# A change to a kernel

A Trainium2 kernel in raw Bass. Each change is traced through the code before it is run; then its result is given, and at the end why.

## The inputs

From the reference program:

~~~python
D_MODEL = 1024
BATCH = 1
SEQ = 512
DEPTH = 1
DEC_BATCH = 8
DEC_SEQ = 1
PAST_LEN = 4096
PAGE_SIZE = 128
CHUNK = 128
A_HEADS = 8
A_HEAD_DIM = D_MODEL // A_HEADS
A_WIDTH = A_HEADS * A_HEAD_DIM
B_HEAD_DIM = 64
B_HEADS = D_MODEL // B_HEAD_DIM
B_WIDTH = B_HEADS * B_HEAD_DIM
W_LORA = 64
A_LORA = 64
G_LORA = 128
SHIFT_WIDTH = 3 * B_WIDTH + W_LORA + A_LORA + G_LORA
OFF_U = 0
OFF_V = A_WIDTH
OFF_SHIFT = 2 * A_WIDTH
OFF_GATE_A = OFF_SHIFT + SHIFT_WIDTH
OFF_GATE_B = OFF_GATE_A + D_MODEL
IN_COLS = OFF_GATE_B + D_MODEL
N_GROUPS = 4
EXPERTS_PER_GROUP = 8
N_EXPERTS = N_GROUPS * EXPERTS_PER_GROUP
TOP_K = 2
D_EXPERT = 256
RMS_EPS = 1e-6
LN_EPS = 1e-5
GN_EPS = 64e-5
kernel_name = 'hybrid_sgu_rwkv7_hmoe_step'
~~~

The reference program's inputs, by name, type and shape:

~~~text
x_prompt: float32 [1, 512, 1024]
x_sample: float32 [8, 1, 1024]
state_wkv: float32 [1, 8, 16, 64, 64]
state_shift: float32 [1, 8, 3328]
norm_mix_w: float32 [1, 1024]
w_in: float32 [1, 1024, 7424]
sgu_ln_w: float32 [1, 8, 128]
sgu_ln_b: float32 [1, 8, 128]
sgu_w_s: float32 [1, 8, 128, 128]
sgu_b: float32 [1, 8, 128]
rwkv_mu: float32 [1, 3328]
w_lora_up: float32 [1, 64, 1024]
w_bias: float32 [1, 1024]
a_lora_up: float32 [1, 64, 1024]
a_bias: float32 [1, 1024]
g_lora_up: float32 [1, 128, 1024]
k_k: float32 [1, 1024]
k_a: float32 [1, 1024]
r_k: float32 [1, 16, 64]
lnx_w: float32 [1, 16, 64]
lnx_b: float32 [1, 16, 64]
proj_a: float32 [1, 1024, 1024]
proj_b: float32 [1, 1024, 1024]
w_out: float32 [1, 1024, 1024]
norm_ffn_w: float32 [1, 1024]
router_group: float32 [1, 1024, 4]
router_group_bias: float32 [1, 4]
router_expert: float32 [1, 1024, 32]
router_expert_bias: float32 [1, 32]
moe_w_gate: float32 [1, 32, 1024, 256]
moe_w_up: float32 [1, 32, 1024, 256]
moe_w_down: float32 [1, 32, 256, 1024]
norm_final_w: float32 [1024]
~~~

## The kernel

This version passes the check below. Parts that the changes do not touch are left out, as marked.

~~~python
import math
from collections import namedtuple
from contextlib import ExitStack
import concourse.bass as bass
from concourse import mybir
F32 = mybir.dt.float32
I32 = mybir.dt.int32
ALU = mybir.AluOpType
ACT = mybir.ActivationFunctionType
AX = mybir.AxisListType
P = 128
D = 1024
NK = D // P
TP = 512
# ... lines 15 to 18 left out
HD = 64
NP = D // P
CH = 64
NC = TP // CH
G = 2
GP = NP // G
# ... lines 25 to 54 left out
    def __init__(self, eng, sem, base=0):
        self.eng, self.sem, self.n, self.base = eng, sem, 0, base
# ... lines 57 to 70 left out
        step.did(eng.scalar_tensor_tensor(out=t, in0=t, scalar=-0.5, in1=x, op0=ALU.mult, op1=ALU.mult))
        step.wait()
        step.did(eng.scalar_tensor_tensor(out=y, in0=t, scalar=1.5, in1=y, op0=ALU.add, op1=ALU.mult))
# ... lines 74 to 92 left out
def constants(eng, m, step, s_ident, wide):
    def select(view, op, base, pattern, cm, fill):
        step.wait()
        step.did(eng.affine_select(out=view, in_=view, compare_op=op, fill=fill, base=base,
                                   pattern=pattern, channel_multiplier=cm))
    step.did(eng.memset(m.ident[:, :], 0.0))
# ... lines 99 to 103 left out
    select(m.ident[:, :], ALU.not_equal, 0, [[-1, P]], 1, 1.0)
# ... lines 105 to 123 left out
    for half in range(2):
        own = slice(HD * half, HD * (half + 1))
        step.did(eng.tensor_copy(m.levels[own, :, :], wide[own, :, own]))
        step.did(eng.tensor_copy(m.ident2[own, :], m.ident[own, own]))
# ... lines 128 to 132 left out
    step.did(eng.scalar_tensor_tensor(out=out, in0=diff[:, :], scalar=mu, in1=cols[:, 1:T + 1],
                                      op0=ALU.mult, op1=ALU.add))
    step.wait()
def first_rows(eng, m, pair, own, sem):
    other = slice(HD, P) if own.start == 0 else slice(0, HD)
    which = own.start // HD
    first = m.cum[own, pair, 0:CH]
    then = m.cum[own, pair, 1:CH + 1]
    eng.tensor_tensor(m.bk[own, pair, own], m.br[own, pair, 0:CH], m.pi[own, pair, :], ALU.mult).then_inc(sem, 1)
    eng.tensor_tensor(m.bk[own, pair, other], m.k[own, pair, 0:CH], m.pi[own, pair, :], ALU.mult).then_inc(sem, 1)
    eng.tensor_tensor(m.L[own, pair, which, 0:CH], m.kk[own, pair, 0:CH], first, ALU.mult).then_inc(sem, 1)
    eng.tensor_tensor(m.L[own, pair, which, CH:P], m.r[own, pair, 0:CH], then, ALU.mult).then_inc(sem, 1)
# ... lines 145 to 187 left out
def product(eng, bank, w, x, first=True, last=True):
# ... lines 189 to 194 left out
def rkv_blocks(m, w, s):
# ... lines 196 to 202 left out
    elif s % 2 == 0:
# ... lines 204 to 208 left out
def phase_inputs(nc, m, a):
    ctx, sb, ps, sem = open_phase(nc)
    with ctx:
# ... lines 212 to 214 left out
        before = [sb(f"rk_before{e}", [P, T]) for e in range(2)]
        tw = sb("rk_tw", [P, T])
        ta = [sb(f"rk_ta{e}", [P, T]) for e in range(2)]
        carry = sb("rk_carry", [P, NC, CH + 1])
# ... lines 219 to 245 left out
        lo, hi = slice(0, HD), slice(HD, P)
# ... lines 247 to 251 left out
        s_vec, s_sq, s_ms, s_rstd, s_scaled, s_xt, s_xe, s_zero, s_table, s_vt, s_ve, s_shift, s_ident, s_const = \
            (sem("t_" + n) for n in ("vec", "sq", "ms", "rstd", "scaled", "xt", "xe", "zero", "table", "vt", "ve", "shift",
                                     "ident", "const"))
# ... lines 255 to 270 left out
        def _(eng):
# ... lines 272 to 289 left out
            def rows_of_pair(p):
                eng.wait_ge(s_ex, p + 1)
                eng.wait_ge(s_norm_used, p + 1)
                if p < NP - 1:
                    first_rows(eng, m, p, lo, s_first)
                first_rows(eng, m, p, hi, s_first)
# ... lines 296 to 340 left out
        def _(eng):
            def turn_x(at, j):
# ... lines 343 to 347 left out
                for h in range(2):
                    if at >= 2:
                        eng.wait_ge(s_xe, 2 * (at - 2) + h + 1)
                    for k in range(4):
                        kk = 4 * h + k
                        last = eng.transpose(psx[2 * (at % 2) + h][:, k * n:(k + 1) * n], x_tile[j][:, kk * P:(kk + 1) * P],
                                             m.ident[0:n, 0:n])
# ... lines 355 to 357 left out
            eng.transpose(psv[:, 0:NVEC], rows[0:NVEC, :], m.ident[0:NVEC, 0:NVEC]).then_inc(s_vt, 1)
            eng.wait_ge(s_shift, 16)
            for n in range(2):
                last = eng.transpose(pst[:, n * SHIFT_ROWS:(n + 1) * SHIFT_ROWS], shift_rows[:, n, :],
                                     m.ident[0:SHIFT_ROWS, 0:SHIFT_ROWS])
# ... lines 363 to 365 left out
            for n in range(2):
# ... lines 367 to 375 left out
                if n == 0:
                    eng.wait_ge(s_wm, 1)
                    for h in range(NP):
                        last = eng.transpose(psw[:, h // 4, (h % 4) * P:(h % 4 + 1) * P], ws[:, h, :], m.ident[:, :])
# ... lines 380 to 383 left out
            def low_rank(p):
# ... lines 385 to 390 left out
                for half in range(2):
                    at = slice(half * TH, (half + 1) * TH)
                    zw = eng.matmul(psz[:, half, 0:TH], lw[lo, e, :], m.lora_in[lo, at], start=True, stop=True)
                    za = eng.matmul(pss[:, half, 0:TH], lw[hi, e, :], m.lora_in[hi, at], start=True, stop=True)
                zw.then_inc(s_zw, 1)
                za.then_inc(s_za, 1)
            def head_sums(p):
# ... lines 398 to 403 left out
                for half in range(2):
                    at = slice(half * TH, (half + 1) * TH)
                    for own, other in ((lo, hi), (hi, lo)):
                        ss = eng.matmul(pss[own, half, 0:TH], m.ones[own, 0:HD], m.bonus[own, p, at], start=True, stop=True)
                        bo = eng.matmul(psz[own, half, 0:TH], m.ones[other, 0:HD], m.v[other, p, at], start=True, stop=True)
# ... lines 409 to 447 left out
        def _(eng):
            eng.wait_ge(s_zero, 1)
# ... lines 450 to 463 left out
            for j in range(2, NT):
                eng.activation(x_tile[j], x_tile[j], ACT.Copy, scale=rstd[:, j:j + 1]).then_inc(s_scaled_late, 1)
            def turned(s):
# ... lines 467 to 469 left out
                eng.activation(cols[s % 2][0][:, late], bank_x[:, 0:TH], ACT.Copy).then_inc(s_t1, 1)
            for n in range(2):
                eng.wait_ge(s_lp, n + 1)
                eng.activation(split(xcols[:, n, 1:T + 1]), halves(psl[n]), ACT.Copy).then_inc(s_le, 1)
                if n:
                    turned(0)
                eng.wait_ge(s_xs, n + 1)
                if n == 0:
                    eng.activation(m.lora_in[0:HD, :], xs[0:HD, 0, :], ACT.Tanh).then_inc(s_lora, 1)
                    eng.activation(m.lora_in[HD:P, :], xs[HD:P, 0, :], ACT.Copy).then_inc(s_lora, 1)
# ... lines 480 to 492 left out
            def kept_sums(p):
                eng.wait_ge(s_bo, p + 1)
                eng.activation(split(ta[p % 2][:, :]), halves(psz), ACT.Copy).then_inc(s_bo_read, 1)
# ... lines 496 to 521 left out
            def shifted(s, e):
# ... lines 523 to 529 left out
                eng.activation(m.shift_last[:, :, c], src[:, TP:T + 1], ACT.Copy)
                eng.activation(before[e][:, TP:T], prev[:, c, :], ACT.Copy)
                eng.activation(before[e][:, 1:TP], src[:, 1:TP], ACT.Copy, scale=mu).then_inc(s_before, 1)
            def first_block(s):
                eng.wait_ge(s_prod, 7 * s + 3)
                eng.activation(cols[s % 2][0][:, early], bank_x[:, 0:TH], ACT.Copy).then_inc(s_xf, 1)
            for i in range(NP // 2):
                p, s = 2 * i, 3 * i
                if i:
                    turned(s)
# ... lines 540 to 549 left out
                turned(s + 1)
# ... lines 551 to 555 left out
                turned(s + 2)
# ... lines 557 to 571 left out
        def _(eng):
# ... lines 573 to 585 left out
            eng.memset(ms[:, :], 1.0).then_inc(s_zero, 1)
# ... lines 587 to 686 left out
            def products(p):
                eng.wait_ge(s_mixed, 2 * (p // 2 * 3 + 1) + p % 2 + 1)
                step.wait()
                for own, other in ((lo, hi), (hi, lo)):
                    last = eng.scalar_tensor_tensor(out=m.v[other, p, :], in0=m.r[own, p, :], scalar=vec(m, "r_k")[own, p:p + 1],
                                                    in1=m.k[own, p, :], op0=ALU.mult, op1=ALU.mult)
# ... lines 693 to 759 left out
            values(p + 1)
            eng.wait_ge(s_ex, NP)
            eng.wait_ge(s_norm_used, NP)
            first_rows(eng, m, NP - 1, lo, s_first)
            bonus(p + 1)
def load_uv(eng, m, a, slot, h):
    for n, off in enumerate((OFF_V, 0)):
        eng.dma_start(m.w_uv[:, slot, n], w_cols(a["w_in"], slice(h * P + off, h * P + off + P))).then_inc(m.s_uv[slot], 16)
def phase_chunks(nc, m, a):
    ctx, sb, ps, sem = open_phase(nc)
    with ctx:
        pi, L, bk = m.pi, m.L, m.bk
        bkt = sb("ck_bkt", [P, NP, P])
        wv = sb("ck_wv", [P, NP, 2, HD])
        mbs = [sb(f"ck_mb{n}", [P, NP, P]) for n in range(2)]
        nb = sb("ck_nb", [P, NP, CH])
        X = sb("ck_X", [P, NP, CH])
        Z = sb("ck_Z", [P, NP, CH])
        V = sb("ck_V", [P, NP, CH])
        rh = sb("ck_rh", [P, NP, HD])
        st = sb("ck_st", [P, NP, HD])
        sh = m.lora_in[0:3 * NSH, 0:3 * P].rearrange("r (n c) -> r n c", n=3)
        sto = m.kk_flat[0:HD, 0:NP * P].rearrange("i (n c) -> i n c", c=P)
        bank = [[m.psv[:, 0], m.psv[:, 1], ps("ck_b02", [P, 512]), ps("ck_b03", [P, 512])],
                [ps(f"ck_b1{n}", [P, 512]) for n in range(4)]]
        s_step, s_zero, s_px, s_pi, s_ar, s_bk, s_fin, s_sto, s_out = \
            (sem("k_" + n) for n in ("step", "zero", "px", "pi", "ar", "bk", "fin", "sto", "out"))
        s_lw, s_sv, s_sh, s_sv_e, s_sh_e, s_t2 = (sem("k_" + n) for n in ("lw", "sv", "sh", "sv_e", "sh_e", "t2"))
        first_v, first_u = m.w_uv[:, 0, 0], m.w_uv[:, 0, 1]
        def pair_sems(name):
            return [sem(f"k_{name}{g}") for g in range(G)]
        s_eo, s_tk, s_tb, s_zt, s_w, s_x, s_z, s_rhs, s_ry, s_u, s_y, s_s = \
            (pair_sems(n) for n in ("eo", "tk", "tb", "zt", "w", "x", "z", "rhs", "ry", "u", "y", "s"))
        s_mb, s_lk, s_nb, s_bkt, s_v_e, s_x1, s_z1, s_w_e, s_x_e, s_z_e, s_rh_e, s_u_e, s_y_e, s_st, s_s0 = \
            (pair_sems(n) for n in ("mb", "lk", "nb", "bkt", "v_e", "x1", "z1", "w_e", "x_e", "z_e", "rh_e", "u_e",
                                    "y_e", "st", "s0"))
        NL = len(LEVELS)
        block = ctx.enter_context(nc.Block())
        def grp(g):
            return slice(g * GP, (g + 1) * GP)
        def b4(ap):
            return ap[:, 0:GP * P].rearrange("p (n c) -> p n c", c=P)
        def b64(ap, at=0):
            return ap[:, at:at + GP * HD].rearrange("p (n c) -> p n c", c=HD)
        lo, hi = slice(0, HD), slice(HD, P)
        def heads(g):
            for n in range(GP):
                for own, other in ((lo, hi), (hi, lo)):
                    yield n, g * GP + n, own, other
        def tokens(c):
            return slice(c * CH, (c + 1) * CH)
        def running(c, first, last):
            return m.cum[:, :, c * (CH + 1) + first:c * (CH + 1) + last]
        def a_rows(eng, c, rows, which):
            eng.tensor_tensor(L[rows, :, which, 0:CH], m.kk[rows, :, tokens(c)], running(c, 0, CH)[rows], ALU.mult)\
               .then_inc(s_ar, 1)
        def r_rows(eng, c, rows, which):
            eng.tensor_tensor(L[rows, :, which, CH:P], m.r[rows, :, tokens(c)], running(c, 1, CH + 1)[rows], ALU.mult)\
               .then_inc(s_ar, 1)
        def b_k_rows(eng, c, rows):
            at = tokens(c)
            others = hi if rows == lo else lo
            eng.tensor_tensor(bk[rows, :, rows], m.br[rows, :, at], pi[rows, :, :], ALU.mult).then_inc(s_bk, 1)
            eng.tensor_tensor(bk[rows, :, others], m.k[rows, :, at], pi[rows, :, :], ALU.mult).then_inc(s_bk, 1)
        @block.tensor
        def _(eng):
            def scores(c, g):
                b = bank[g]
                if c:
                    eng.wait_ge(s_ar, c * 4)
                    eng.wait_ge(s_bk, c * 4)
                    eng.wait_ge(s_rh_e[g], 2 * c)
                    eng.wait_ge(s_w_e[g], c * NL)
                for n in range(GP):
                    p = g * GP + n
                    for rows, which in ((lo, 0), (hi, 1)):
                        eng.matmul(b4(b[0])[rows, n, :], bk[rows, p, rows], L[rows, p, which, :], start=True, stop=True)
                    for rows, others, which in ((lo, hi, 0), (hi, lo, 1)):
                        last = eng.matmul(b4(b[1])[others, n, :], bk[rows, p, others], L[rows, p, which, :],
                                          start=True, stop=True)
# ... lines 840 to 846 stand in the diff
            def turn_bk(c, g):
                b = bank[g]
                if c:
                    eng.wait_ge(s_st[g], c)
                elif g == 1:
                    eng.wait_ge(s_sh_e, 1)
                for n in range(GP):
                    p = g * GP + n
# ... lines 855 to 868 stand in the diff
                        eng.wait_ge(s_z1[g], c + 1)
                        eng.wait_ge(s_lk[g], 2 * c + 2)
                    else:
                        eng.wait_ge(s_z_e[g], c * (NL - 1) + lv)
                    for n, p, own, other in heads(g):
                        last = eng.matmul(b64(bank[g][1])[other if lv else own, n, :], nb[own, p, :], Z[own, p, :],
                                          start=True, stop=True)
                    last.then_inc(s_w[g], 1)
                for g in range(G):
                    if lv == 2:
                        old_rhs(c, g)
                    if lv == 3:
                        old_y(c, g)
                for g in range(G):
# ... lines 883 to 888 stand in the diff
                    for n, p, own, other in heads(g):
                        at = other if lv else own
                        if lv < NL - 1:
                            new_z = eng.matmul(b64(bank[g][2])[own, n, :], X[at, p, :], V[at, p, :], start=True, stop=True)
                        new_x = eng.matmul(b64(bank[g][3])[other, n, :], V[at, p, :], X[at, p, :], start=True, stop=True)
                    if lv < NL - 1:
                        new_z.then_inc(s_z[g], 1)
                    new_x.then_inc(s_x[g], 1)
            def old_rhs(c, g):
                eng.wait_ge(s_s0[g], c * 2 + 2)
                for n in range(GP):
                    p = g * GP + n
                    eng.matmul(b64(bank[g][0])[hi, n, :], L[:, p, 0, 0:CH], wv[:, p, 0, :], start=True, stop=True)
                    last = eng.matmul(b64(bank[g][0])[lo, n, :], L[:, p, 1, 0:CH], wv[:, p, 1, :], start=True, stop=True)
                last.then_inc(s_rhs[g], 1)
            def old_y(c, g):
                eng.wait_ge(s_rh_e[g], c * 2 + 1)
                for n in range(GP):
                    p = g * GP + n
                    eng.matmul(b64(bank[g][0], GP * HD)[lo, n, :], wv[:, p, 0, :], L[:, p, 0, CH:P], start=True, stop=True)
                    last = eng.matmul(b64(bank[g][0], GP * HD)[hi, n, :], wv[:, p, 1, :], L[:, p, 1, CH:P], start=True, stop=True)
                last.then_inc(s_ry[g], 1)
            def corrected(c, g):
                eng.wait_ge(s_rh_e[g], c * 2 + 2)
                eng.wait_ge(s_x_e[g], c * NL + NL)
                for n, p, own, other in heads(g):
                    last = eng.matmul(b64(bank[g][2])[own, n, :], X[other, p, :], rh[other, p, :], start=True, stop=True)
                last.then_inc(s_u[g], 1)
            def new_state(c, g):
                eng.wait_ge(s_u_e[g], c * 2 + 2)
                for n in range(GP):
                    p = g * GP + n
                    eng.matmul(b64(bank[g][2])[lo, n, :], bkt[:, p, 0:HD], wv[:, p, 0, :], start=True, stop=True)
                    last = eng.matmul(b64(bank[g][2])[hi, n, :], bkt[:, p, HD:P], wv[:, p, 1, :], start=True, stop=True)
# ... lines 923 to 932 stand in the diff
                                     m.shift_last[:, 3 * n:3 * n + 3, :].rearrange("p t c -> p (t c)"), m.ident[:, :])
            last.then_inc(s_sh, 1)
            scores(0, 0)
            scores(0, 1)
            eng.wait_ge(s_lw, 6)
            for n in range(6):
                for rows in (lo, hi):
# ... lines 940 to 952 stand in the diff
                    scores(c + 1, 0)
                for g in range(G):
                    corrected(c, g)
                if c + 1 < NC:
                    scores(c + 1, 1)
                for g in range(G):
                    new_state(c, g)
                for g in range(G):
                    new_y(c, g)
            for g in range(G):
                eng.wait_ge(s_st[g], NC)
                for n in range(GP):
                    last = eng.transpose(b4(bank[g][2])[0:HD, n, :], st[:, g * GP + n, :], m.ident[:, :])
                last.then_inc(s_fin, 1)
            x = row_blocks(m.xT, m.xS)
            eng.wait_ge(m.s_uv[0], 32)
            product(eng, m.psv[:, 0], first_v[:, 0:NK // 2, :], x.a11, last=False).then_inc(m.s_hp, 1)
            eng.wait_ge(s_t2, 2 * (NK // 2))
            product(eng, m.psv[:, 1], m.t2_first, x.s2, last=False).then_inc(m.s_hp, 1)
        @block.scalar
        def _(eng):
            def exponentials(c):
                if c > 1:
                    eng.wait_ge(s_bk, c * 4 - 4)
                eng.activation(pi[:, :, :], running(c, 1, CH + 1), ACT.Exp, scale=-1.0).then_inc(s_pi, 1)
                eng.wait_ge(s_pi, c)
                eng.activation(running(c, 0, CH + 1), running(c, 0, CH + 1), ACT.Exp).then_inc(s_px, 1)
            eng.activation(V[:, 1, :].rearrange("p (b n) -> p b n", b=TS), m.lw_sample[:, :, :].rearrange("p n b -> p b n"),
                           ACT.Exp).then_inc(s_lw, 1)
            for n, t in ((0, m.r), (2, m.k), (3, m.v), (4, m.kk), (5, m.br)):
                eng.activation(V[:, n, :].rearrange("p (b n) -> p b n", b=TS), t[:, :, TP:T].rearrange("p n b -> p b n"),
                               ACT.Copy).then_inc(s_lw, 1)
            eng.wait_ge(s_sh, 1)
            eng.activation(sh[:, :, :], bank[1][2][0:3 * NSH, 0:3 * P].rearrange("r (n c) -> r n c", n=3), ACT.Copy)\
               .then_inc(s_sh_e, 1)
# ... lines 988 to 994 stand in the diff
                for g in range(G):
                    if c:
                        eng.wait_ge(s_st[g], c)
                        eng.wait_ge(s_y[g], c)
                        eng.activation(wv[lo, grp(g), 0, :], st[lo, grp(g), :], ACT.Copy).then_inc(s_s0[g], 1)
# ... lines 1000 to 1008 stand in the diff
                            eng.wait_ge(s_z[g], c * (NL - 1) + lv + 1)
                            eng.activation(Z[:, grp(g), :], b64(bank[g][2]), ACT.Copy).then_inc(s_z_e[g], 1)
                    if lv == 2:
                        for g in range(G):
                            eng.wait_ge(s_rhs[g], c + 1)
                            eng.activation(rh[:, grp(g), :], b64(bank[g][0]), ACT.Copy).then_inc(s_rh_e[g], 1)
                    for g in range(G):
                        eng.wait_ge(s_x[g], c * NL + lv + 1)
                        eng.activation(X[:, grp(g), :], b64(bank[g][3]), ACT.Copy).then_inc(s_x_e[g], 1)
                    if lv == 0 and c + 1 < NC:
                        exponentials(c + 1)
                    if lv == 3:
                        for g in range(G):
                            eng.wait_ge(s_ry[g], c + 1)
                            eng.activation(m.r[:, grp(g), tokens(c)], b64(bank[g][0], GP * HD), ACT.Copy).then_inc(s_rh_e[g], 1)
                for g in range(G):
                    eng.wait_ge(s_u[g], c + 1)
                    eng.activation(wv[lo, grp(g), 0, :], b64(bank[g][2])[lo], ACT.Copy).then_inc(s_u_e[g], 1)
            for g in range(G):
                eng.wait_ge(s_fin, g + 1)
                eng.activation(sto[:, grp(g), :], b4(bank[g][2])[0:HD], ACT.Copy).then_inc(s_sto, 1)
        @block.vector
        def _(eng):
            step = Steps(eng, s_step)
            def masked_n(c, g):
                eng.wait_ge(s_eo[g], c + 1)
                eng.tensor_tensor(mbs[c % 2][:, grp(g), :], b4(bank[g][0]),
                                  m.causal[:, :].unsqueeze(1).to_broadcast([P, GP, P]), ALU.mult).then_inc(s_mb[g], 1)
            def masked_k(c, g, rows, which):
                mask = m.causal[:, :].unsqueeze(1).to_broadcast([P, GP, P])
                eng.wait_ge(s_eo[g], c + 1)
                eng.tensor_tensor(L[rows, grp(g), which, :], b4(bank[g][1])[rows], mask[rows], ALU.mult).then_inc(s_lk[g], 1)
            def corrected(c, g):
                eng.wait_ge(s_u[g], c + 1)
                eng.tensor_copy(wv[hi, grp(g), 1, :], b64(bank[g][2])[hi]).then_inc(s_u_e[g], 1)
            def new_state(c, g):
                eng.wait_ge(s_s[g], c + 1)
                if c:
                    eng.wait_ge(s_s0[g], c * 2 + 2)
                step.did(eng.tensor_tensor(st[:, grp(g), :], b64(bank[g][2]), st[:, grp(g), :], ALU.add))
                step.wait()
                eng.tensor_tensor(st[:, grp(g), :], st[:, grp(g), :],
                                  running(c, CH, CH + 1)[:, grp(g), :].to_broadcast([P, GP, HD]), ALU.mult).then_inc(s_st[g], 1)
                y = m.r[:, grp(g), tokens(c)]
                eng.wait_ge(s_y[g], c + 1)
                eng.wait_ge(s_rh_e[g], c * 2 + 2)
                eng.tensor_tensor(y, b64(bank[g][3]), y, ALU.add).then_inc(s_y_e[g], 1)
            for g in range(G):
                masked_n(0, g)
            for g in range(G):
                masked_k(0, g, hi, 0)
# ... lines 1060 to 1068 stand in the diff
                    for g in range(G):
                        eng.wait_ge(s_w[g], c * NL + lv + 1)
                        eng.tensor_tensor(V[:, grp(g), :], b64(bank[g][1]),
                                          m.levels[:, lv + 1, :].unsqueeze(1).to_broadcast([P, GP, CH]), ALU.mult)\
                           .then_inc(s_w_e[g], 1)
                    if lv == 2 and c + 1 < NC:
                        eng.wait_ge(s_px, c + 1)
                        eng.wait_ge(s_rhs[0], c + 1)
                        eng.wait_ge(s_rhs[1], c + 1)
                        a_rows(eng, c + 1, lo, 0)
                    if lv == 3 and c + 1 < NC:
                        eng.wait_ge(s_ry[0], c + 1)
                        eng.wait_ge(s_ry[1], c + 1)
                        r_rows(eng, c + 1, lo, 0)
                if c + 1 < NC:
                    masked_n(c + 1, 0)
                    masked_k(c + 1, 0, hi, 0)
                for g in range(G):
                    corrected(c, g)
                if c + 1 < NC:
                    masked_k(c + 1, 0, lo, 1)
                    masked_n(c + 1, 1)
                for g in range(G):
                    new_state(c, g)
                if c + 1 < NC:
                    masked_k(c + 1, 1, hi, 0)
                    masked_k(c + 1, 1, lo, 1)
        @block.gpsimd
        def _(eng):
            def with_diagonal(c, g):
                eng.wait_ge(s_mb[g], c + 1)
                eng.tensor_tensor(nb[:, grp(g), :], mbs[c % 2][:, grp(g), 0:CH],
                                  m.ident2[:, :].unsqueeze(1).to_broadcast([P, GP, CH]), ALU.add).then_inc(s_nb[g], 1)
                eng.wait_ge(s_nb[g], c + 1)
                if c:
                    eng.wait_ge(s_u[g], c)
                eng.tensor_tensor(X[:, grp(g), :], nb[:, grp(g), :],
                                  m.levels[:, 0, :].unsqueeze(1).to_broadcast([P, GP, CH]), ALU.mult).then_inc(s_x1[g], 1)
            eng.memset(st[:, :, :], 0.0).then_inc(s_zero, 1)
            eng.memset(wv[:, :, :, :], 0.0).then_inc(s_zero, 1)
            eng.wait_ge(s_zero, 2)
            for g in range(G):
                eng.sem_inc(s_s0[g], 2)
            for g in range(G):
# ... lines 1113 to 1120 stand in the diff
                eng.wait_ge(s_rhs[0], c + 1)
                eng.wait_ge(s_rhs[1], c + 1)
                a_rows(eng, c + 1, hi, 1)
                eng.wait_ge(s_ry[0], c + 1)
                eng.wait_ge(s_ry[1], c + 1)
                r_rows(eng, c + 1, hi, 1)
                for g in range(G):
                    with_diagonal(c + 1, g)
                eng.wait_ge(s_x1[1], c + 2)
                for g in range(G):
                    eng.wait_ge(s_st[g], c + 1)
                    eng.wait_ge(s_y[g], c + 1)
                    eng.tensor_copy(wv[hi, grp(g), 1, :], st[hi, grp(g), :]).then_inc(s_s0[g], 1)
            for g in range(G):
                eng.wait_ge(s_s0[g], 2 * NC)
            eng.wait_ge(m.s_uv[0], 32)
            for k in range(NK // 2):
                eng.tensor_tensor(first_u[:, k, :], first_u[:, k, :], first_v[:, k, :], ALU.subtract).then_inc(s_t2, 1)
            eng.wait_ge(s_t2, NK // 2)
            for k in range(NK // 2):
                eng.tensor_tensor(m.t2_first[:, k, :], first_u[:, NK // 2 + k, :], first_u[:, k, :], ALU.subtract).then_inc(s_t2, 1)
        @block.sync
        def _(eng):
            for h in range(2):
                load_uv(eng, m, a, h, h)
            eng.wait_ge(s_sh_e, 1)
            eng.dma_start(a["new_shift_prompt"][0, 0].rearrange("(c p) -> c p", p=P), sh[0:NSH, 0, :]).then_inc(s_out, 16)
            eng.dma_start(a["new_shift_sample"][0, 0:2].rearrange("t (c p) -> (t c) p", p=P), sh[NSH:3 * NSH, 0, :]).then_inc(s_out, 16)
            for n in range(1, 3):
                eng.dma_start(a["new_shift_sample"][0, 3 * n - 1:3 * n + 2].rearrange("t (c p) -> (t c) p", p=P), sh[:, n, :])\
                   .then_inc(s_out, 16)
            eng.wait_ge(s_sto, G)
            eng.dma_start(a["new_wkv_prompt"][0, 0].rearrange("(n e) i j -> i n e j", e=2),
                          sto[:, :, :].rearrange("i n (e j) -> i n e j", e=2)).then_inc(m.s_wkv, 16)
            eng.wait_ge(s_out, 64)
def phase_gating(nc, m, a):
    ctx, sb, ps, sem = open_phase(nc)
    with ctx:
        lnw = sb("uv_lnw", [P, D])
        lnb = sb("uv_lnb", [P, D])
        sbias = sb("uv_sb", [P, D])
        gv = sb("uv_gv", [P, 2, T])
        gu = sb("uv_gu", [P, 2, T])
        vn = sb("uv_vn", [P, NT, P])
        vns = sb("uv_vns", [TS, D])
        st = sb("uv_st", [P, NT + 1, 6])
        mv = sb("uv_mv", [P, NT + 1, 2])
        lnv = sb("uv_lnv", [P, NT + 1])
        rstd = sb("uv_rstd", [P, NT + 1])
        eps = sb("uv_eps", [P, 1])
        pause = sb("uv_pause", [P, 1])
        T1 = sb("uv_T1", [P, 2, 8, HD])
        dots = sb("uv_dots", [P, 2, HD])
        dot = sb("uv_dot", [P, 2])
        bank_x, bank_y = m.psv[:, 0], m.psv[:, 1]
        bank_w = ps("uv_psw3", [P, 512])
        pst = ps("uv_pst", [P, 512])
        psx = ps("uv_psx", [P, 512])
        psw = ps("uv_psw", [P, 512])
        pss = ps("uv_pss", [P, 512])
        kept = ps("uv_kept", [P, 512])
        (s_row, s_bias, s_xf, s_gv, s_gu, s_t, s_t1, s_sum, s_mv, s_ln, s_rs, s_vn, s_sp, s_ya, s_step, s_zero, s_eps, s_cv,
         s_ws, s_piece, s_pool) = \
            (sem("u_" + n) for n in ("row", "bias", "xf", "gv", "gu", "t", "t1", "sum", "mv", "ln", "rs", "vn", "sp", "ya", "step",
                                     "zero", "eps", "cv", "ws", "piece", "pool"))
        r, wd, k, v, aa, b = (m.sv[:, n, :] for n in range(6))
        aa_kept, wr_kept = kept[:, 0:HD], kept[:, HD:2 * HD]
        part = lambda j: slice(8 * j, 8 * j + 8)
        over_i = lambda x: x.unsqueeze(1).to_broadcast([P, 8, HD])
        early, late = slice(0, TH), slice(TH, T)
        x = row_blocks(m.xT, m.xS)
        blocks = lambda h: head_blocks(m, h) if h < NP else set_blocks(m, h - NP)
        tile_a = lambda h: gv[:, h % 2, :] if h < NP else m.g[:, 0, 0, :]
        tile_b = lambda h: gu[:, h % 2, :] if h < NP else m.g[:, 0, 1, :]
        block = ctx.enter_context(nc.Block())
        row = lambda ap: ap.rearrange("l h d -> l (h d)").partition_broadcast(P).rearrange("p l d -> p (l d)")
        @block.sync
        def _(eng):
            for t, src in ((lnw, a["sgu_ln_w"]), (lnb, a["sgu_ln_b"])):
                eng.dma_start(t[:, :], row(src)).then_inc(s_row, 16)
# ... lines 1201 to 1219 left out
        def _(eng):
            def turn_v(h):
                eng.wait_ge(s_xf, h + 1)
                eng.wait_ge(s_gv, h + 1)
                if h:
                    eng.wait_ge(s_vn, h)
                for c in range(NT):
                    eng.transpose(pst[:, c * P:(c + 1) * P], gv[:, h % 2, c * P:(c + 1) * P], m.ident[:, :])
                eng.transpose(psx[0:TS, 0:P], gv[:, h % 2, TP:T], m.ident[:, :]).then_inc(s_t, 1)
            def spatial(h):
# ... lines 1230 to 1234 left out
                eng.transpose(psw[:, 0:TS], vns[0:TS, h * P:(h + 1) * P], m.ident[0:TS, 0:TS]).then_inc(s_sp, 1)
            for h in range(NP + 1):
# ... lines 1237 to 1239 left out
                if h:
# ... lines 1241 to 1246 left out
                    turn_v(h - 1)
# ... lines 1248 to 1290 left out
        def _(eng):
# ... lines 1292 to 1297 left out
            for h in range(NP + 1):
# ... lines 1299 to 1302 left out
                eng.activation(tile_a(h)[:, late], bank_x[:, 0:TH], ACT.Copy).then_inc(s_t1, 1)
# ... lines 1304 to 1312 left out
        def _(eng):
# ... lines 1314 to 1337 left out
            def turned(c):
# ... lines 1339 to 1341 left out
            def moments(h):
                eng.wait_ge(s_t, h + 1)
                for c in range(NT + 1):
                    step.did(eng.bn_stats(st[0:rows(c), c, :], turned(c)))
# ... lines 1346 to 1351 left out
            def centred(h):
                if h == 0:
                    eng.wait_ge(s_row, 32)
                for c in range(NT + 1):
                    step.did(eng.scalar_tensor_tensor(out=turned(c), in0=turned(c), scalar=mv[0:rows(c), c, 0:1],
                                                      in1=lnw[0:rows(c), h * P:(h + 1) * P], op0=ALU.subtract, op1=ALU.mult))
            def normed(h):
                eng.wait_ge(s_rs, h + 1)
                step.wait()
                for c in (NT, *range(NT)):
                    out = vn[:, c, :] if c < NT else vns[:, h * P:(h + 1) * P]
                    ins = eng.scalar_tensor_tensor(out=out, in0=turned(c), scalar=rstd[0:rows(c), c:c + 1],
# ... lines 1364 to 1397 left out
            eng.memset(mv[:, :, :], 1.0).then_inc(s_zero, 1)
            eng.wait_ge(s_zero, 1)
# ... lines 1400 to 1433 left out
def phase_merge(nc, m, a):
    ctx, sb, ps, sem = open_phase(nc)
    with ctx:
# ... lines 1437 to 1449 left out
        turned, means, squares = psq[:, 0:HD], psq[:, HD:2 * HD], psq[:, 2 * HD:3 * HD]
# ... lines 1451 to 1458 left out
        lo, hi = slice(0, HD), slice(HD, P)
# ... lines 1460 to 1501 left out
        def _(eng):
# ... lines 1503 to 1520 left out
            def sample_turned():
                for rows in (lo, hi):
                    last = eng.matmul(turned[rows, :], m.ys[rows, :], m.ident[rows, rows], start=True, stop=True)
# ... lines 1524 to 1589 left out
        def _(eng):
# ... lines 1591 to 1601 left out
            for i in range(1, n_sets):
# ... lines 1603 to 1608 left out
                elif kind == "branch" and q > NP // 2:
                    eng.wait_ge(s_mg, q - NP // 2)
                eng.activation(dst[:, 0, late], bank_x[:, 0:TH], ACT.Copy).then_inc(s_t1, 1)
# ... lines 1612 to 1618 left out
                if p < NP:
# ... lines 1620 to 1622 left out
                    eng.activation(split(og[:, p % 3, :]), halves(psl), ACT.Copy).then_inc(s_og, 1)
                    eng.wait_ge(s_og, p + 1)
                    eng.activation(ogs[:, p, :], og[:, p % 3, TP:T], ACT.Copy).then_inc(s_ogs, 1)
# ... lines 1626 to 1638 left out
        def _(eng):
# ... lines 1640 to 1669 left out
            def sample_rows():
                eng.wait_ge(s_yst, 1)
                eng.tensor_copy(y_sample.rearrange("p n b -> p b n"), turned.rearrange("p (b n) -> p b n", b=TS))\
# ... lines 1673 to 1814 left out
def load_gate_up(eng, m, a, x, expert, halved=False):
# ... lines 1816 to 1827 left out
def phase_tail(nc, m, a):
# ... lines 1829 to 1831 left out
    with ctx:
# ... lines 1833 to 1922 left out
        (s_w, s_o, s_os, s_lo, s_x2, s_sq, s_ms, s_xn, s_t1, s_t2, s_ts, s_te, s_te2, s_tes, s_r, s_lg, s_rts, s_zero,
         s_step) = (sem("o_" + n) for n in ("w", "o", "os", "lo", "x2", "sq", "ms", "xn", "t1", "t2", "ts", "te", "te2",
                                            "tes", "r", "lg", "rts", "zero", "step"))
        s_io, s_mb, s_rank, s_pick, s_slot, s_tot, s_listed, s_need, s_over, s_listed_x, s_d, s_e, s_exp, s_passes = \
# ... lines 1927 to 1929 left out
        s_y = [sem(f"e_y{n}") for n in range(2)]
# ... lines 1931 to 1951 left out
        def _(eng):
# ... lines 1953 to 1998 left out
            eng.wait_ge(s_y[0], n * 16 + NE // 2 * 16)
            eng.wait_ge(s_y[1], NE // 2 * 16)
# ... lines 2001 to 2012 left out
        def _(eng):
# ... lines 2014 to 2031 left out
            def scatter(x, rows):
                eng.indirect_dma_start(out=m.d_y2, out_offset=bass.IndirectOffsetOnAxis(ap=rows, axis=0),
                                       in_=yo[:, x, :], in_offset=None, bounds_check=4 * PITCH - 1, oob_is_err=False)\
                   .then_inc(s_y[x], 16)
# ... lines 2036 to 2069 left out
        def _(eng):
# ... lines 2071 to 2088 left out
            def turn_tile(j):
# ... lines 2090 to 2092 left out
                for k in range(4):
                    last = eng.transpose(psT[:, 0, k * P:(k + 1) * P], x2w[:, j, k * P:(k + 1) * P], m.ident[:, :])
# ... lines 2095 to 2097 left out
                for k in range(4):
                    last = eng.transpose(psT[:, 1, k * P:(k + 1) * P], x2w[:, j, (4 + k) * P:(5 + k) * P], m.ident[:, :])
                last.then_inc(s_t2, 1)
            def turn_sample():
                eng.wait_ge(s_x2, nth_of[NT])
                for k in range(NK):
                    last = eng.transpose(turned_s[:, k, :], x2s[0:TS, k * P:(k + 1) * P], m.ident[0:TS, 0:TS])
# ... lines 2105 to 2130 left out
            def turn_first():
                eng.wait_ge(s_first, 1)
                for q in range(4):
                    last = eng.transpose(psT[:, q // 2, (q % 2) * P:(q % 2 + 1) * P], yo[:, 0, q * P:(q + 1) * P], m.ident[:, :])
# ... lines 2135 to 2161 left out
            eng.wait_ge(s_mb, 1)
# ... lines 2163 to 2171 left out
            eng.wait_ge(s_mb, 2)
# ... lines 2173 to 2186 left out
            eng.wait_ge(s_mb, 3)
# ... lines 2188 to 2196 left out
            def turn(at):
                for kk in range(NK):
                    last = eng.transpose(psT[:, kk // 4, (kk % 4) * P:(kk % 4 + 1) * P], xg[:, at, kk * P:(kk + 1) * P],
                                         m.ident[:, :])
# ... lines 2201 to 2212 left out
            def turn_h(out):
                eng.transpose(psh[:, 0:P], sg[:, out, :], m.ident[:, :]).then_inc(s_ht, 1)
# ... lines 2215 to 2220 left out
            def turn_pair(p):
                eng.wait_ge(s_in[p % 2], 16 * (p // 2 + p % 2))
                if p > 1:
                    eng.wait_ge(s_xgT, 2 * p)
                turn(p % 2)
# ... lines 2226 to 2233 left out
            for k in range(NE):
# ... lines 2235 to 2249 left out
                if turned_at(k):
                    turn_pair(turned_at(k))
# ... lines 2252 to 2281 left out
            def kept(ps2, j):
                for h in range(2):
                    eng.matmul(ps2[:, h, :], m.ident[:, :], fx[:, j, h * 512:(h + 1) * 512], start=True, stop=False,
# ... lines 2285 to 2304 left out
        def _(eng):
# ... lines 2306 to 2316 left out
            def evacuate(j, half, s_from, s_to):
# ... lines 2318 to 2320 left out
                eng.activation(xnT[:, j % 2, 4 * half:4 * half + 4, :], psT[:, half, :].rearrange("p (k t) -> p k t", t=P),
                               ACT.Copy).then_inc(s_to, 1)
            eng.wait_ge(s_zero, 1)
# ... lines 2324 to 2342 left out
            def rows(at):
                eng.activation(xgT[:, at, 0:4, :], psT[:, 0, :].rearrange("p (k s) -> p k s", s=P), ACT.Copy).then_inc(s_xgT, 1)
# ... lines 2345 to 2347 left out
            eng.activation(yo[:, 0, :], psA[:, 0, :], ACT.Copy).then_inc(s_first, 1)
            eng.wait_ge(s_first_t, 1)
            to = xgT[:, 0, :, 0:CAP].rearrange("p (h q) s -> p q h s", h=2)
            for b in range(2):
                eng.activation(to[:, 2 * b:2 * b + 2], psT[:, b, 0:2 * P].rearrange("p (q h s) -> p q h s", q=2, h=2),
                               ACT.Copy).then_inc(s_xgT, 1)
# ... lines 2354 to 2360 left out
            def hidden(out):
                eng.activation(hT[:, out, :, :], psh[:, 0:P].rearrange("p (k s) -> p k s", s=CAP), ACT.Copy).then_inc(s_hte, 1)
# ... lines 2363 to 2402 left out
            def scale_final(i, nth):
                eng.wait_ge(s_gain, nth)
                eng.wait_ge(s_root, i + 1)
                eng.activation(gained[final[i]], gained[final[i]], ACT.Copy, scale=rstd[0:size[final[i]], i:i + 1]).then_inc(s_rows, 1)
# ... lines 2407 to 2416 left out
        def _(eng):
# ... lines 2418 to 2423 left out
            eng.memset(ms[:, :], 1.0).then_inc(s_zero, 1)
# ... lines 2425 to 2449 left out
            def choose(group):
# ... lines 2451 to 2482 left out
                eng.tensor_tensor(member[:, here, :], oh[:, 0, here, :], oh[:, 1, here, :], ALU.add).then_inc(s_mb, 1)
# ... lines 2484 to 2511 left out
            def turned(at):
# ... lines 2513 to 2569 left out
            def result_block(k):
                eng.wait_ge(s_down, k + 1)
                if k >= 2:
                    eng.wait_ge(s_y[k % 2], 16 * (k // 2))
# ... lines 2574 to 2629 left out
            def diagonals():
                eng.wait_ge(s_gu, NE - 4)
                for d, j in enumerate((0, 1, 2)):
                    for c in range(2):
                        step.did(eng.tensor_scalar(diag[:, d, c, :], m.ident[:, :], m.weight[:, c, at[j]:at[j] + 1], None, ALU.mult))
                step.wait()
                eng.sem_inc(s_diag, 1)
            for k in range(NE):
# ... lines 2638 to 2642 left out
                if turned_at(k):
                    eng.wait_ge(s_t, turned_at(k) + 1)
                    turned(turned_at(k) % 2)
# ... lines 2646 to 2658 left out
            with eng.Fori(0, n) as q:
# ... lines 2660 to 2665 left out
                eng.wait_ge(s_y[0], q * 16 + NE // 2 * 16)
# ... lines 2667 to 2670 left out
                turned(0)
# ... lines 2672 to 2723 left out
def build(nc, a):
# ... lines 2725 to 2734 left out
    with whole:
# ... lines 2736 to 2748 left out
        m.ident, m.below, m.ones = (sb(n, [P, P]) for n in ("ident", "below", "ones"))
# ... lines 2750 to 2756 left out
        spare = sb("spare", [P, NP * NC * (CH + 1)])
# ... lines 2758 to 2834 left out
~~~

## The check

Each version is built for the chip and then run in the instruction-level simulator with its race detector on. The run must end, and the outputs must be finite and agree with the reference within bounds. A version can fail by a data race, a semaphore race, a deadlock, NaN or inf, wrong values, a read of memory that it has not written, or a refusal by the build. The simulator fills memory that was never written with NaN and refuses most reads of bytes that still belong to an earlier tile.

## Change 1, to the kernel above

~~~diff
--- before.py
+++ after.py
@@ -840,7 +840,7 @@
                 last.then_inc(s_eo[g], 1)
             def turn_x(c, g):
                 eng.wait_ge(s_x1[g], c + 1)
-                eng.wait_ge(s_mb[g], c + 1)
+                eng.wait_ge(s_v_e[g], 2 * c + 2)
                 for n, p, own, other in heads(g):
                     last = eng.matmul(b64(bank[g][0])[own, n, :], X[own, p, :], m.ident[own, own], start=True, stop=True)
                 last.then_inc(s_zt[g], 1)
@@ -855,14 +855,15 @@
                     last = eng.transpose(b4(b[2])[:, n, :], bk[:, p, :], m.ident[:, :])
                 last.then_inc(s_tk[g], 1)
             def turn_v(c, g):
-                b = bank[g]
-                if c:
-                    eng.wait_ge(s_y_e[g], c)
-                elif g == 1:
-                    eng.wait_ge(s_sv_e, 1)
-                for n, p, own, other in heads(g):
-                    last = eng.matmul(b64(b[3])[other, n, :], m.v[own, p, tokens(c)], m.ident[own, own], start=True, stop=True)
+                eng.wait_ge(s_mb[g], c + 1)
+                for n in range(GP):
+                    last = turn_pair(c, g, n)
                 last.then_inc(s_tb[g], 1)
+            def turn_pair(c, g, n):
+                for own, other in ((lo, hi), (hi, lo)):
+                    last = eng.matmul(b64(bank[g][0], GP * HD)[other, n, :], m.v[own, g * GP + n, tokens(c)], m.ident[own, own],
+                                      start=True, stop=True)
+                return last
             def level(c, lv):
                 for g in range(G):
                     if lv == 0:
@@ -883,6 +884,10 @@
                     if lv == 0:
                         eng.wait_ge(s_bkt[g], c + 1)
                         eng.wait_ge(s_v_e[g], c * 2 + 2)
+                        if c:
+                            eng.wait_ge(s_y_e[g], c)
+                        elif g == 1:
+                            eng.wait_ge(s_sv_e, 1)
                     else:
                         eng.wait_ge(s_x_e[g], c * NL + lv)
                     eng.wait_ge(s_w_e[g], c * NL + lv + 1)
@@ -923,10 +928,16 @@
                 last.then_inc(s_s[g], 1)
             def new_y(c, g):
                 mb = mbs[c % 2]
+                if c + 1 < NC:
+                    eng.wait_ge(s_mb[g], c + 2)
                 for n in range(GP):
                     p = g * GP + n
+                    if c + 1 < NC:
+                        turned = turn_pair(c + 1, g, n)
                     eng.matmul(b64(bank[g][3])[lo, n, :], wv[lo, p, 0, :], mb[lo, p, CH:P], start=True, stop=True)
                     last = eng.matmul(b64(bank[g][3])[hi, n, :], wv[hi, p, 1, :], mb[hi, p, CH:P], start=True, stop=True)
+                if c + 1 < NC:
+                    turned.then_inc(s_tb[g], 1)
                 last.then_inc(s_y[g], 1)
             for n in range(3):
                 last = eng.transpose(bank[1][2][0:3 * NSH, n * P:(n + 1) * P],
@@ -940,13 +951,13 @@
                     last = eng.matmul(bank[1][3][rows, n * HD:(n + 1) * HD],
                                       V[rows, n, :], m.ident[rows, rows], start=True, stop=True)
             last.then_inc(s_sv, 1)
+            for g in range(G):
+                turn_v(0, g)
             for c in range(NC):
                 for g in range(G):
                     turn_x(c, g)
                 for g in range(G):
                     turn_bk(c, g)
-                for g in range(G):
-                    turn_v(c, g)
                 for lv in range(NL):
                     level(c, lv)
                 if c + 1 < NC:
@@ -988,7 +999,14 @@
             eng.wait_ge(s_sv, 1)
             eng.activation(m.sv[:, :, :], bank[1][3][:, 0:6 * HD].rearrange("p (n j) -> p n j", n=6), ACT.Copy)\
                .then_inc(s_sv_e, 1)
+            eng.wait_ge(s_zero, 2)
             for c in range(NC):
+                for g in range(G):
+                    eng.wait_ge(s_tb[g], c + 1)
+                    if c:
+                        eng.wait_ge(s_y[g], c)
+                    eng.activation(wv[hi, grp(g), 0, :], b64(bank[g][0], GP * HD)[hi], ACT.Copy).then_inc(s_v_e[g], 1)
+                    eng.activation(wv[lo, grp(g), 1, :], b64(bank[g][0], GP * HD)[lo], ACT.Copy).then_inc(s_v_e[g], 1)
                 for g in range(G):
                     eng.wait_ge(s_zt[g], c + 1)
                     eng.activation(Z[:, grp(g), :], b64(bank[g][0]), ACT.Copy).then_inc(s_z1[g], 1)
@@ -1000,9 +1018,6 @@
                 for g in range(G):
                     eng.wait_ge(s_tk[g], c + 1)
                     eng.activation(bkt[:, grp(g), :], b4(bank[g][2]), ACT.Copy).then_inc(s_bkt[g], 1)
-                eng.wait_ge(s_tb[1], c + 1)
-                eng.activation(wv[hi, grp(1), 0, :], b64(bank[1][3])[hi], ACT.Copy).then_inc(s_v_e[1], 1)
-                eng.activation(wv[lo, grp(1), 1, :], b64(bank[1][3])[lo], ACT.Copy).then_inc(s_v_e[1], 1)
                 for lv in range(NL):
                     if lv < NL - 1:
                         for g in range(G):
@@ -1060,9 +1075,6 @@
                 masked_k(0, g, lo, 1)
             eng.wait_ge(s_zero, 2)
             for c in range(NC):
-                eng.wait_ge(s_tb[0], c + 1)
-                eng.tensor_copy(wv[hi, grp(0), 0, :], b64(bank[0][3])[hi]).then_inc(s_v_e[0], 1)
-                eng.tensor_copy(wv[lo, grp(0), 1, :], b64(bank[0][3])[lo]).then_inc(s_v_e[0], 1)
                 for lv in range(NL):
                     if lv == 0 and c == 0:
                         eng.wait_ge(s_sv, 1)
@@ -1113,8 +1125,8 @@
                 with_diagonal(0, g)
             for c in range(NC - 1):
                 eng.wait_ge(s_pi, c + 1)
-                eng.wait_ge(s_tb[0], c + 1)
-                eng.wait_ge(s_tb[1], c + 1)
+                eng.wait_ge(s_tk[0], c + 1)
+                eng.wait_ge(s_tk[1], c + 1)
                 for rows in (lo, hi):
                     b_k_rows(eng, c + 1, rows)
                 eng.wait_ge(s_px, c + 1)
~~~

### Trace

1. The hunks in order.
 - turn_x: the `s_mb[g] >= c+1` wait becomes `s_v_e[g] >= 2c+2`.
 - turn_v: now waits `s_mb[g]`. Its output moves from bank[g][3] to bank[g][0] at column GP*HD = 256. turn_pair is new.
 - level lv 0: the `s_y_e[g] >= c` and `s_sv_e >= 1` waits move here.
 - new_y: waits `s_mb[g] >= c+2`, interleaves turn_pair(c+1,g,n) and increments s_tb[g].
 - PE main: turn_v(0,g) stands before the loop; the call inside it is gone.
 - scalar: waits `s_zero >= 2`; each chunk begins with the wv[hi,·,0] and wv[lo,·,1] copies for both groups, after s_tb and s_y. The old group 1 copies go.
 - vector: the group 0 copies go.
 - gpsimd: two s_tb waits become s_tk waits.

2. Geometry. GP = 8/2 = 4, so b4 covers 4*128 = 512 columns, the whole bank. b64(ap,256) covers 256..511 and stays inside. turn_x and old_rhs use columns 0..255 of bank[g][0]; old_y uses 256..511. Each matmul is a start=True, stop=True single, so clearing written bits loses no partial sum: by the Trainium skill (PSUM), only bits are cleared, not data.

3. Can turn_pair overwrite scores before masked_n reads them? For c=0, turn_v(0,g) waits `s_mb[g] >= 1`, and masked_n(0,g) increments it on reading bank[g][0]. For chunk 4, written in new_y(3,g), the wait is s_mb[g] >= 5, which is masked_n(4,g)'s increment. Chunk 7 is written in new_y(6,g) with s_mb >= 8. new_y(7) takes neither branch. Overwriting is excluded.

4. Does the scalar engine still read the upper half of bank[g][0] from old_y(c) then? scores(c+1,g) waited `s_rh_e[g] >= 2(c+1)`, the second increment of chunk c, made by the m.r copy. PE has passed that wait already, so no other engine is in the bank.

5. Does anything overwrite the turned v before it is copied? The next PE writer of bank[g][0] is turn_x(c,g), now behind `s_v_e[g] >= 2c+2`. Scalar gives two increments per chunk and group: 2 after chunk 0, 10 after chunk 4, 16 after chunk 7. The wait needs 2, 10, 16. Both reads are complete before PE touches the bank, so a bank collision is excluded too. The dropped s_mb wait in turn_x is covered by the one PE passed in turn_v or in new_y(c-1).

6. Row tiles. The Trainium skill (PSUM) says two TensorE writes from different row tiles of one tiling mode into one bank and quadrant collide. turn_pair sends lo rows to hi outputs and hi rows to lo outputs, so each output half always has the same row half. The y matmuls between them go to bank[g][3]. The scores in bank 0 had the opposite mapping, but s_mb proves them complete; turn_x follows s_v_e. In bank 3, the last new_x was read under s_x_e before corrected. Mixed row tiles in flight on one bank quadrant do not arise.

7. wv writes at chunk start. Readers in the previous chunk are old_rhs, old_y, new_state (all rows of wv[:,p,0] and wv[:,p,1]) and new_y. Scalar waits `s_tb[g] >= c+1` and `s_y[g] >= c`. s_y[g] rises on the last matmul of new_y(c-1,g), later on PE than all those readers of group g, and the Trainium skill states that MATMULs complete in program order. s_tb alone would miss the final two y matmuls, and the s_y wait supplies them. In chunk 0 the competing write is the gpsimd memset, ordered by the new `s_zero >= 2`.

8. Are v rows in wv before use? old_rhs(c) waits only s_s0, but PE passed `s_v_e >= 2c+2` in turn_x and again in level 0. Other writers take the other quarters: wv[lo,·,0] by scalar and wv[hi,·,1] by gpsimd and vector. These do not overlap the moved copies.

9. Bank[g][3] lost its turn_v write. The first writer in chunk c is now new_x at lv 0. It sits after `s_y_e[g] >= c`, vector's read of y(c-1), or for c=0, g=1 after s_sv_e, scalar's read of the sample columns. The first loop of level writes bank 1, and turn_bk writes bank 2 under s_st or s_sh_e. No write to bank 3 slips ahead of the moved waits.

10. gpsimd. b_k_rows(c+1) overwrites bk, read by scores(c) and the turn_bk(c,g) transposes. `s_tk[0]` and `s_tk[1] >= c+1` rise on the last transpose of each group, and scores(c) is earlier on PE. s_tb now rises earlier, before turn_bk(c), and by itself would have been too weak. nb and X rewrites still wait s_mb and s_u.

11. Did removing the vector s_tb wait expose anything? Vector's next writes are V after s_w[g], L after s_rhs, s_ry or s_eo, wv after s_u, mbs after s_eo, st after s_s, and m.r after s_y. Each is a later PE event than the removed one. mbs[c%2] is rewritten for c+2 only after s_eo[g] >= c+3, past new_y(c).

12. Deadlock at the start. PE: shift transposes, scores, s_lw (scalar does those first), s_sv, turn_v(0,0) on s_mb[0], turn_v(0,1) on s_mb[1]. Vector begins with both masked_n(0,g), needing only s_eo. Scalar passes s_sh, s_sv and s_zero, then s_tb[0] and s_tb[1]; PE issues both before turn_x waits for s_v_e. This runs.

13. Deadlock at a middle boundary, c=3. PE: scores(4,0), corrected(3,·), scores(4,1), new_state(3,·), then new_y(3,0) on s_mb[0] >= 5 and new_y(3,1) on s_mb[1] >= 5. Vector: masked_n(4,0), masked_k, corrected(3,·) on s_u, masked_k, masked_n(4,1) on s_eo[1] >= 5, and only then new_state(3,·), which needs s_y. Every need of masked_n(4,1) is issued on PE before new_y(3,0). Scalar finishes its s_u_e copies before it waits for s_tb[0] >= 5 and s_y[0] >= 4, and PE asks scalar for nothing in between. turn_x(4,0) needs s_x1 >= 5, from gpsimd after s_mb and s_u >= 4. No cycle. At c=7, no s_tb is expected or produced beyond 8.

14. Semaphore order. s_tb[g] reaches 1 in turn_v(0) and c+2 in new_y(c): 8 at the end. s_v_e[g] now has one incrementing engine for both groups. turn_bk(c+1)'s s_tk increment follows gpsimd's s_x1, so gpsimd's wait at c+1 cannot be met by the wrong increment.

15. Legality. The new PSUM reads are on scalar, the sources are fp32 and land in SBUF; gpsimd gets no PSUM operand. The end of the phase reuses m.psv[:,0], whose last read, the m.r copy of chunk 7, is awaited by corrected as s_rh_e >= 16. turned, in new_y, is bound whenever c+1 < NC holds.

16. Weighing. No fault came up. The riskiest access is turn_pair(c+1) in the upper half of bank[g][0], right after the scores. It is closed in front by `eng.wait_ge(s_mb[g], c + 2)` and behind by turn_x's `eng.wait_ge(s_v_e[g], 2 * c + 2)`. A pass is forecast.

Verdict before the run: it passes the check (chance of passing: 93 in 100).

### Result

The version passed the check.

## Why change 1 passed

A near version failed with a data race:

~~~text
RaceCondition: Single-core race (core 0)
WRITE(ck_wv) without proper synchronization with prior op WRITE(ck_wv) which is Pool instruction #163, but this WRITE is only synchronized with Pool instructions through #161.
Prior Instruction I-6680 :  PL Memset out=[dt.float32@ck_wv_set:[[1024, 128], [1, 1024]]] mode=Const constant=0  update:S[k_zero]++1
Current Instruction I-5628 : ACT Activation wait:S[k_tb0]>=1 out=[dt.float32@ck_wv_set+65536:[[1024, 64], [128, 4], [1, 64]]] in=[dt.float32@psv_set+65792:[[1024, 64], [1, 256]], 0, 1, 0] func=ActivationFunctionType.Copy  update:S[k_v_e0]++1
~~~

From that version to this one:

~~~diff
--- before.py
+++ after.py
@@ -1000,4 +1000,5 @@
             eng.activation(m.sv[:, :, :], bank[1][3][:, 0:6 * HD].rearrange("p (n j) -> p n j", n=6), ACT.Copy)\
                .then_inc(s_sv_e, 1)
+            eng.wait_ge(s_zero, 2)
             for c in range(NC):
                 for g in range(G):
~~~

The easiest break is chunk 0. GpSimd clears all of `wv` with `eng.memset(wv[:, :, :, :], 0.0)`, and scalar then copies turned v into `wv[hi, grp(g), 0, :]` and `wv[lo, grp(g), 1, :]`.

Before the change, vector's copies followed its own `eng.wait_ge(s_zero, 2)`. Scalar's group 1 copies followed `s_zt`; turn_x gave that only after `s_x1`, which GpSimd raised after its `s_zero` wait. Now the copies precede the `s_zt` wait, and turn_x itself waits for `s_v_e`, so that chain is gone. `s_tb[g]` comes through `s_mb[g]` from vector's masking, which says nothing of the memset.

The added `eng.wait_ge(s_zero, 2)` on scalar restores the order: the two memsets give one increment each, so 2 means both are complete. The near version lacks only this line. Its message names Memset #163 against the Activation that waits `k_tb0` >= 1 and reads `psv_set+65792`, with Pool order known only through #161. The deciding rule is the message's: overlapping writes by two engines need a synchronisation path.

Reuse of bank[g][0] is closed by `eng.wait_ge(s_mb[g], c + 2)` in front and `eng.wait_ge(s_v_e[g], 2 * c + 2)` in turn_x behind.

On a chip. No chip run of this version is shown, and a pass in the simulator leaves that open.

The trace in hindsight. The forecast was right. Step 7 decided it, with "ordered by the new `s_zero >= 2`"; the near run confirms that line was needed. Step 16 ranked the bank reuse riskier; no run removes those waits (not run).

Step 7 is false where it counts new_y among the readers that the moved copies must follow, "the `s_y` wait supplies them". new_y reads `wv[lo, p, 0, :]` and `wv[hi, p, 1, :]`; the moved copies write `wv[hi, ·, 0]` and `wv[lo, ·, 1]`. The last reader of those quarters is new_state, before `s_tb[g]` on the tensor queue.

Step 15's "the sources are fp32" rests on left-out declarations. The pass settles the deadlock doubts of steps 12 and 13 for the simulator only.

To carry over. When a copy into a buffer cleared by another engine is moved ahead of the wait that used to order it, trace whether its new first wait still leads back to the clearing memset, and check which quarter of the buffer each reader really touches.
